# A change to a kernel

A Trainium2 kernel in Tile. Each change is traced through the code before it is run; then its result is given, and at the end why.

## The inputs

From the reference program:

~~~python
D_MODEL = 1024
BATCH = 1
SEQ = 1024
DEPTH = 1
MIX_WIDTH = D_MODEL
ATTN_WIDTH = MIX_WIDTH // 2
CONV_WIDTH = MIX_WIDTH - ATTN_WIDTH
HEAD_DIM = 64
N_HEADS = ATTN_WIDTH // HEAD_DIM
DILATED_PATTERNS = ((128, 1), (512, 4), (2048, 16))
CONV_KERNEL = 31
N_EXPERTS = 16
CAPACITY_FACTOR = 2
D_FF_EXPERT = 2816
ROPE_THETA = 10000.0
EPS = 1e-6
NEG_INF = -1e30
IN_COLS = 3 * ATTN_WIDTH + 2 * CONV_WIDTH
kernel_name = "hybrid_dilated_attn_conformer_ec_moe"
_drawn_inputs = setup_inputs
def setup_inputs(seed: int = 0) -> dict:
    key = jax.random.key(seed)
    ks = jax.random.split(key, 16)
    f32 = jnp.float32
    nrm = lambda k, shape, scale: jax.random.normal(k, shape, f32) * scale
    return {
        "x": jax.random.normal(ks[0], (BATCH, SEQ, D_MODEL), f32),
        "norm1_g": 1.0 + nrm(ks[1], (D_MODEL,), 0.02),
        "w_in": nrm(ks[2], (D_MODEL, IN_COLS), D_MODEL ** -0.5),
        "q_norm_g": 1.0 + nrm(ks[3], (HEAD_DIM,), 0.02),
        "k_norm_g": 1.0 + nrm(ks[4], (HEAD_DIM,), 0.02),
        "conv_dw_w": nrm(ks[5], (CONV_KERNEL, CONV_WIDTH), CONV_KERNEL ** -0.5),
        "conv_dw_b": nrm(ks[6], (CONV_WIDTH,), 0.01),
        "conv_ln_g": 1.0 + nrm(ks[7], (CONV_WIDTH,), 0.02),
        "conv_ln_b": nrm(ks[8], (CONV_WIDTH,), 0.01),
        "w_out": nrm(ks[9], (MIX_WIDTH, D_MODEL), MIX_WIDTH ** -0.5),
        "norm2_g": 1.0 + nrm(ks[10], (D_MODEL,), 0.02),
        "w_router": nrm(ks[11], (D_MODEL, N_EXPERTS), D_MODEL ** -0.5),
        "w1": nrm(ks[12], (N_EXPERTS, D_MODEL, D_FF_EXPERT), D_MODEL ** -0.5),
        "w3": nrm(ks[13], (N_EXPERTS, D_MODEL, D_FF_EXPERT), D_MODEL ** -0.5),
        "w2": nrm(ks[14], (N_EXPERTS, D_FF_EXPERT, D_MODEL), D_FF_EXPERT ** -0.5),
    }
def setup_inputs(seed=0):
    import zlib
    import numpy as np
    out = dict(_drawn_inputs(seed))
    spreads = {}
    factors = {'norm1_g': 4.393,
     'q_norm_g': 8.0,
     'k_norm_g': 8.0,
     'conv_dw_b': 5.033,
     'conv_ln_g': 4.456,
     'conv_ln_b': 8.0,
     'norm2_g': 3.995}
    for name, (base, spread) in spreads.items():
        noise = np.random.default_rng([zlib.crc32(name.encode()), seed]).standard_normal(out[name].shape)
        drawn = base * np.exp(spread * noise) if base else spread * noise
        out[name] = __import__('jax').numpy.asarray(drawn.astype(out[name].dtype))
    for name, factor in factors.items():
        out[name] = (out[name] * factor).astype(out[name].dtype)
    return out
~~~

## The kernel

This version passes the check below. Parts that the changes do not touch are left out, as marked.

~~~python
import itertools
import math
from collections import deque
from contextlib import ExitStack
from functools import partial
import numpy as np
import concourse.bass as bass
import concourse.tile as tile
from concourse import mybir
from concourse.masks import make_identity
F32 = mybir.dt.float32
F32R = mybir.dt.float32r
I32 = mybir.dt.int32
U32 = mybir.dt.uint32
BF16 = mybir.dt.bfloat16
AF = mybir.ActivationFunctionType
ALU = mybir.AluOpType
AX = mybir.AxisListType
P = 128
S = 1024
D = 1024
H = 8
HD = 64
NE = 16
CAP = 128
FF = 2816
EPS = 1e-6
NEG = -1.0e30
TAPS = 31
PADC = 15
VW = 130
NT = S // P
NTILE = 11
VTAPS = (13, 7)
GC = 0
DR = ([0, 1] * 6, 1, 5, 3, [0, 1] * 6)
LOADS = {1: 2, 4: 6}
FA, FQ, FV = (5, 6), ((7, 4, 1), (5, 4, 1)), (6, 6, 3, 0)
def build(ctx, tc, nc, I, out, dbg=None, stop=None):
    dbg = dbg or {}
    V, A, G, T = nc.vector, nc.scalar, nc.gpsimd, nc.tensor
    slots = ctx.enter_context(tc.tile_pool(name="slots", bufs=1))
    small = ctx.enter_context(tc.tile_pool(name="small", bufs=1))
    dram = ctx.enter_context(tc.tile_pool(name="dram", bufs=1, space=bass.MemoryType.DRAM))
    uid = [0]
    def nm(s):
        uid[0] += 1
        return f"{s}_{uid[0]}"
    def slot(i, shape, dt=F32, name="t"):
        return slots.tile([P] + list(shape), dt, tag=f"s{i}", name=nm(name))
    def wide(i, shape, dt=F32, name="b"):
        return slots.tile([P] + list(shape), dt, tag=f"b{i}", name=nm(name))
    def sm(shape, dt=F32, name="c", tag="", bufs=None):
        return small.tile(list(shape), dt, name=nm(name), tag=tag or nm(name), bufs=bufs)
    banks = {}
    def psS(name="S"):
        return banks["S"].tile([P, 2, 512], F32, tag="S", name=nm(name))
    def psA(name="A"):
        return banks["pool"].tile([P, 512], F32, tag="A", name=nm(name))
    def psB(name="B"):
        return banks["pool"].tile([P, 512], F32, tag="B", name=nm(name))
    def psC(name="C"):
        return banks["pool"].tile([P, 2, 512], F32, tag="C", name=nm(name))
    def psT(name="T"):
        return banks["pool"].tile([P, 512], F32, tag="T", name=nm(name))
    def psM(name="M"):
        return banks["pool"].tile([P, 512], F32, tag="M", name=nm(name))
    def psum_pool(name):
        return tc.tile_pool(name=name, bufs=2, space=bass.MemoryType.PSUM)
    def mm3(ps, xh, xl, wh, wl, start, stop_):
        T.matmul(ps, xh, wh, start=start, stop=False)
        T.matmul(ps, xh, wl, start=False, stop=False)
        T.matmul(ps, xl, wh, start=False, stop=stop_)
    def rsqrt(x, n, name):
        r = None
        for r in rsqrt_steps(x, n, name):
            pass
        return r
    def rsqrt_steps(x, n, name):
        r = sm([P, n], F32, name + "r", tag=name + "r", bufs=2)
        a = sm([P, n], F32, name + "a", tag=name + "a", bufs=2)
        V.tensor_scalar(a.bitcast(I32), x.bitcast(I32), 1, None, op0=ALU.logical_shift_right)
        yield r
        V.tensor_scalar(r.bitcast(I32), a.bitcast(I32), -1.0, float(0x5F3759DF), op0=ALU.mult, op1=ALU.add)
        for _ in range(3):
            yield r
            V.tensor_tensor(a, r, r, op=ALU.mult)
            yield r
            V.scalar_tensor_tensor(a, a, -0.5, x, op0=ALU.mult, op1=ALU.mult)
            yield r
            V.scalar_tensor_tensor(r, a, 1.5, r, op0=ALU.add, op1=ALU.mult)
        yield r
    ident = sm([P, P], F32, "ident")
    make_identity(nc, ident)
    g1 = sm([P, 8], F32, "g1")
    A.dma_start(g1, I["g1"])
    cw = sm([P, 4, TAPS + 3], F32, "cw")
    A.dma_start(cw, I["convc"])
    lnh = sm([P, 4, 2], F32, "lnh")
    V.tensor_scalar(lnh, cw[:, :, TAPS + 1:TAPS + 3], 0.5, None, op0=ALU.mult)
    gq = sm([P, 2, HD], F32, "gq", tag="stat")
    A.dma_start(gq, I["qkg"].partition_broadcast(P))
    def load_raw(src, s, name):
        r = slot(s, [2048], F32, name)
        nc.sync.dma_start(r, src)
        return r
    def split(raw, hi, lo):
        A.activation(hi, raw, AF.Copy)
        V.tensor_tensor(lo, raw, hi.bitcast(F32), op=ALU.subtract)
    g2t = sm([P, 8], F32, "g2t")
    A.dma_start(g2t, I["g2t"])
    wrr = sm([P, 8, NE], F32, "wrr")
    A.dma_start(wrr, I["w_router"])
    wr = sm([P, 8, 2, NE], F32R, "wr")
    def router_weights():
        V.tensor_tensor(wrr, wrr, g2t[:, :, None].to_broadcast([P, 8, NE]), op=ALU.mult)
        split(wrr, wr[:, :, 0], wr[:, :, 1])
    order = ExitStack()
    pools = ExitStack()
    banks["S"] = pools.enter_context(psum_pool("pss"))
    banks["pool"] = order.enter_context(psum_pool("psz"))
    x_v = I["x"].rearrange("(t p) d -> p t d", p=P)
    xT_v = I["xT"].rearrange("(j p) s -> p j s", p=P)
    raw_ab = {0: slot(8, [2048], F32, "rawab")}
    nc.sync.dma_start(raw_ab[0][:, 0:1024], I["w_ab"][0, :, 0:1024])
    xr = [slot(20 + i, [2, 1024], F32, "xr") for i in range(4)]
    xw = [wide(i, [2, 2, 1024], F32, "xs") for i in range(2)]
    xs = [xw[i // 2][:, i % 2] for i in range(4)]
    for half in range(2):
        c = slice(512 * half, 512 * half + 512)
        for j in range(0, 8, 2):
            nc.sync.dma_start(xr[j // 2][:, :, c], xT_v[:, j:j + 2, c])
        if half == 0:
            nc.sync.dma_start(raw_ab[0][:, 1024:2048], I["w_ab"][0, :, 1024:2048])
    raw_ab[1] = slot(9, [2048], F32, "rawab")
    for t in range(0, NT, 2):
        nc.sync.dma_start(xs[t // 2], x_v[:, t:t + 2])
        if t >= 4:
            c = slice(1024 * (t == 6), 1024 + 1024 * (t == 6))
            nc.sync.dma_start(raw_ab[1][:, c], I["w_ab"][1, :, c])
    def split_ab(i):
        raw = raw_ab[i] if i in raw_ab else load_raw(I["w_ab"][i], 8 + i % 2, "rawab")
        wh = slot(10 + 2 * (i % 2), [2, 8, P], F32R, "wabh")
        wl = slot(11 + 2 * (i % 2), [2, 8, P], F32R, "wabl")
        rv = raw.rearrange("p (a j c) -> p a j c", a=2, j=8)
        for a in range(2):
            split(rv[:, a], wh[:, a], wl[:, a])
        return wh, wl
    hT = [slot(j, [2, 1024], F32R, "hT") for j in range(8)]
    def split_h(half):
        c = slice(512 * half, 512 * half + 512)
        for j in range(8):
            src = xr[j // 2][:, j % 2, c]
            A.activation(hT[j][:, 0, c], src, AF.Copy, scale=g1[:, j:j + 1])
            V.scalar_tensor_tensor(hT[j][:, 1, c], src, g1[:, j:j + 1], hT[j][:, 0, c].bitcast(F32),
                                   op0=ALU.mult, op1=ALU.subtract)
    wab = {0: split_ab(0)}
    split_h(0)
    split_h(1)
    ss = sm([P, 8], F32, "ss")
    for t in range(NT):
        xt = xs[t // 2][:, t % 2]
        if t % 2:
            junk = sm([P, 1024], F32, "junk", tag="tmp4", bufs=1)
            A.activation(junk, xt, AF.Square, accum_out=ss[:, t:t + 1])
        else:
            junk = slot(13, [1024], F32, "junk")
            V.tensor_tensor_reduce(junk, xt, xt, scale=1.0, scalar=0.0, op0=ALU.mult, op1=ALU.add,
                                   accum_out=ss[:, t:t + 1])
    ms = sm([P, 8], F32, "ms")
    V.tensor_scalar(ms, ss, 1.0 / D, EPS, op0=ALU.mult, op1=ALU.add)
    rx = rsqrt(ms, 8, "rx")
    epsr = sm([P, 2, 8], F32, "epsr")
    V.tensor_scalar(epsr[:, 0], ms, HD * EPS, None, op0=ALU.mult)
    V.tensor_scalar(epsr[:, 1], ms, EPS, None, op0=ALU.mult)
    wab[1] = split_ab(1)
    rbc = slot(22, [1024], F32, "rbc")
    for half in range(2):
        pt = (psC("rb") if half == 0 else pt)
        for t in range(4):
            T.transpose(pt[:, half, t * P:(t + 1) * P], rx[:, 4 * half + t:4 * half + t + 1].to_broadcast([P, P]), ident)
        A.activation(rbc[:, 512 * half:512 * half + 512], pt[:, half], AF.Copy)
    UW = S + 2 * PADC
    u2 = [slot(18 + i, [2, UW], F32, "u") for i in range(2)]
    for i in range(4):
        G.memset(u2[i // 2][:, i % 2, 0:PADC], 0.0)
        G.memset(u2[i // 2][:, i % 2, PADC + S:], 0.0)
    acc2 = [slot(20 + i, [2, 1024], F32, "acc") for i in range(2)]
    def tap(E, out, acc, i, k):
        uv = u2[i // 2][:, i % 2, k:k + S]
        if acc is None:
            E.tensor_scalar(out, uv, cw[:, i, k:k + 1], cw[:, i, TAPS:TAPS + 1] if k == 0 else 0.0,
                            op0=ALU.mult, op1=ALU.add)
        else:
            E.scalar_tensor_tensor(out, uv, cw[:, i, k:k + 1], acc, op0=ALU.mult, op1=ALU.add)
    def taps(i, n, np_):
        ps = psC("cv").rearrange("p a b -> p (a b)")
        acc = acc2[i // 2][:, i % 2]
        for k in range(n):
            to = ps if k < np_ else acc
            tap(V, to, to if k else None, i, k)
            if k + 1 == np_:
                A.activation(acc, ps, AF.Copy)
            yield
    def taps_pool(i, k0, out, tmp):
        for k in range(k0, TAPS):
            if k == k0:
                tap(G, out, None, i, k)
            else:
                tap(G, tmp, None, i, k)
                G.tensor_tensor(out, out, tmp, op=ALU.add)
    conv = iter(())
    def fill(n):
        for _ in range(n):
            next(conv, None)
    def load_pieces(c):
        return [load_raw(I["w_qkv"][c, jh], 8 + jh, "rawqkv").rearrange("p (j c) -> p j c", j=4) for jh in range(2)]
    def piece_hi(raw, i):
        w = slot(10 + i, [2, 2, 512], F32R, "wqkv")
        A.activation(w[:, 0], raw[i // 2][:, 2 * (i % 2):2 * (i % 2) + 2], AF.Copy)
        return w
    def piece_lo(raw, i, w):
        V.tensor_tensor(w[:, 1], raw[i // 2][:, 2 * (i % 2):2 * (i % 2) + 2], w[:, 0].bitcast(F32), op=ALU.subtract)
    order2 = ExitStack()
    order2.enter_context(tc.manual_schedule(
        engines={mybir.EngineType.DVE, mybir.EngineType.PE, mybir.EngineType.Activation}))
    for i in range(4):
        wh, wl = wab[i]
        pab = [psC("pb") if i == 1 else psS("pb"), psS("pa")]
        for a, half in ((0, 0), (1, 0), (0, 1), (1, 1)) if i == 0 else ((0, 0), (0, 1), (1, 0), (1, 1)):
                c = slice(512 * half, 512 * half + 512)
                for j in range(8):
                    mm3(pab[a][:, half], wh[:, a, j], wl[:, a, j], hT[j][:, 0, c], hT[j][:, 1, c],
                        j == 0, j == 7)
        sg = sm([P, 2, 512], F32, "sg", tag="tmp4", bufs=1)
        uv = u2[i // 2][:, i % 2]
        if 0 < i < 3:
            wab[i + 1] = split_ab(i + 1)
        if i == 3:
            raw = load_pieces(0)
            w = []
            for k in range(2):
                w.append(piece_hi(raw, k))
                piece_lo(raw, k, w[k])
        fill(FA[0])
        for half in range(2):
            c = slice(512 * half, 512 * half + 512)
            V.tensor_tensor(sg[:, half], pab[0][:, half], rbc[:, c], op=ALU.mult)
            A.activation(sg[:, half], sg[:, half], AF.Sigmoid)
        fill(FA[1])
        for half in range(2):
            c = slice(512 * half, 512 * half + 512)
            V.tensor_tensor(sg[:, half], sg[:, half], rbc[:, c], op=ALU.mult)
        for half in range(2):
            V.tensor_tensor(uv[:, PADC + 512 * half:PADC + 512 * half + 512], pab[1][:, half], sg[:, half],
                            op=ALU.mult)
        if i < 3:
            conv = itertools.chain(conv, taps(i, *((TAPS, TAPS) if i < 2 else VTAPS)))
    vs = dram.tile([S + P, H * VW], F32, name="vs")
    zrow = slot(23, [H * VW], F32, "zrow")
    G.memset(zrow, 0.0)
    nc.sync.dma_start(vs[0:64, :], zrow[0:64])
    nc.sync.dma_start(vs[S + 64:S + 128, :], zrow[0:64])
    rope = slot(23, [4, NT, HD], F32, "rope")
    nc.sync.dma_start(rope[:, 0:2], I["rope"])
    for i in (1, 0):
        gb = gq[:, i, None, :].to_broadcast([P, NT, HD])
        G.tensor_tensor(rope[:, 2 * i], rope[:, 0], gb, op=ALU.mult)
        for h0, h1 in ((0, 32), (32, 0)):
            gs = gq[:, i, None, h1:h1 + 32].to_broadcast([P, NT, 32])
            G.tensor_tensor(rope[:, 2 * i + 1, :, h0:h0 + 32], rope[:, 1, :, h0:h0 + 32], gs, op=ALU.mult)
    qkb = [wide(i, [2, NT, 2, P], F32, "qkb") for i in range(2)]
    def z_pair(ps, tp, w):
        for j in range(8):
            wj = w[j // 2]
            for k in range(2):
                tok = slice((2 * tp + k) * P, (2 * tp + k + 1) * P)
                mm3(ps[:, k], hT[j][:, 0, tok], hT[j][:, 1, tok], wj[:, 0, j % 2], wj[:, 1, j % 2], j == 0, j == 7)
    for k in range(2, 4):
        w.append(piece_hi(raw, k))
        piece_lo(raw, k, w[k])
    def rotate(c, tp, yt, s2):
        yh = yt.rearrange("p k (h d) -> p (k h) d", d=HD)
        for k in range(2):
            t = 2 * tp + k
            V.tensor_scalar(s2[:, 8 * k:8 * k + 8], s2[:, 8 * k:8 * k + 8], 1.0 if c == 0 else 1.0 / HD,
                            epsr[:, c, t:t + 1], op0=ALU.mult, op1=ALU.add)
        yield
        r = None
        for r in rsqrt_steps(s2, 16, "rqk"):
            yield
        V.tensor_tensor(yh, yh, r[:, :, None].to_broadcast([P, 16, HD]), op=ALU.mult)
        yield
        y4 = yt.rearrange("p k (h d) -> p k h d", d=HD)
        t2 = sm([P, 2, H, HD], F32, "t2", tag="tmp4", bufs=1)
        tt = slice(2 * tp, 2 * tp + 2)
        for h0, h1 in ((0, 32), (32, 0)):
            V.tensor_tensor(t2[:, :, :, h0:h0 + 32], y4[:, :, :, h1:h1 + 32],
                            rope[:, 2 * c + 1, tt, None, h0:h0 + 32].to_broadcast([P, 2, H, 32]), op=ALU.mult)
        yield
        V.tensor_tensor(y4, y4, rope[:, 2 * c, tt, None, :].to_broadcast([P, 2, H, HD]), op=ALU.mult)
        yield
        for i in range(2):
            V.tensor_tensor(qkb[i][:, :, tt, c].rearrange("p a k d -> p k a d"),
                            yt.rearrange("p k (a d) -> p k a d", a=4)[:, :, 2 * i:2 * i + 2],
                            t2.rearrange("p k (a e) d -> p k a (e d)", a=4)[:, :, 2 * i:2 * i + 2], op=ALU.add)
    def mix(steps, others):
        others = list(others)
        n = 0
        for _ in steps:
            n += 1
            while others and others[0][0] <= n:
                others.pop(0)[1]()
        for _, f in others:
            f()
    yt2 = slot(22, [2, 2, 512], F32, "yt")
    before = None
    for c in range(2):
        raw = load_pieces(c + 1)
        for tp in range(4):
            ps = psS("pqk")
            z_pair(ps, tp, w)
            if tp == 3:
                w = [piece_hi(raw, k) for k in range(4)]
                piece_lo(raw, 0, w[0])
            yt = yt2[:, tp % 2]
            A.activation(yt, ps, AF.Copy)
            s2 = sm([P, 16], F32, "s2", tag="s2", bufs=2)
            yh = yt.rearrange("p k (h d) -> p (k h) d", d=HD)
            for kh in range(16):
                A.activation(sm([P, HD], F32, "sq", tag="sq", bufs=1), yh[:, kh], AF.Square,
                             accum_out=s2[:, kh:kh + 1])
            if tp == 3:
                others = [(n, partial(piece_lo, raw, k, w[k])) for k, n in ((1, 12), (2, 13), (3, 99))]
            else:
                others = [(3 * n, partial(fill, 1)) for n in range(FQ[c][tp])]
            mix(rotate(*before) if before is not None else (), others)
            before = c, tp, yt, s2
    QQ = slot(23, [2, 1024], F32R, "QQ")
    KK = [None, None]
    stg = [None, None]
    def stage(hp, which, halves, bank):
        if halves[0] == 0:
            stg[which] = slot(8 + which, [2, 1024], F32R, "stg")
        for i, half in enumerate(halves):
            for t in range(4):
                T.transpose(bank[i][:, t * P:(t + 1) * P], qkb[hp // 2][:, hp % 2, 4 * half + t, which], ident)
        for i, half in enumerate(halves):
            c = slice(512 * half, 512 * half + 512)
            A.activation(stg[which][:, 0, c], bank[i], AF.Copy)
            V.tensor_tensor(stg[which][:, 1, c], bank[i], stg[which][:, 0, c].bitcast(F32), op=ALU.subtract)
    def stage_half(hp, which, half):
        stage(hp, which, (half,), [psM("st")])
    def spread(k2, which):
        rows = slice(64 * k2, 64 * k2 + 64)
        for i in range(2):
            to = slice(64 * i, 64 * i + 64)
            if which == 0:
                nc.sync.dma_start(QQ[to, k2].bitcast(F32), stg[0][rows, i].bitcast(F32))
            else:
                nc.sync.dma_start(KK[k2][to].bitcast(F32), stg[1][rows].bitcast(F32))
    vst = slot(22, [2, H, VW], F32R, "vst")
    for c, b in ((HD, 1.0), (VW - 1, 0.0)):
        A.activation(vst[:, :, :, c], rope[:, 0, 0:2, 0:H], AF.Copy, scale=0.0, bias=b)
    for tp in range(4):
        ps = psS("pv")
        z_pair(ps, tp, w)
        if tp == 0:
            mix(rotate(*before), [(3 * n, partial(fill, 1)) for n in range(FV[tp])])
        for k in range(2):
            t = 2 * tp + k
            pv = ps[:, k].rearrange("p (h d) -> p h d", d=HD)
            A.activation(vst[:, k, :, 0:HD], pv, AF.Copy, scale=rx[:, t:t + 1])
        for k in range(2):
            t = 2 * tp + k
            pv = ps[:, k].rearrange("p (h d) -> p h d", d=HD)
            V.scalar_tensor_tensor(vst[:, k, :, HD + 1:VW - 1], pv, rx[:, t:t + 1], vst[:, k, :, 0:HD].bitcast(F32),
                                   op0=ALU.mult, op1=ALU.subtract)
            nc.sync.dma_start(vs[64 + t * P:64 + (t + 1) * P, :],
                              vst[:, k].bitcast(F32).rearrange("p h d -> p (h d)"))
        if tp < 2 and stop != "z":
            bank = psC("st")
            stage(0, tp, (0, 1), [bank[:, 0], bank[:, 1]])
            if tp == 0:
                spread(0, 0)
                spread(1, 0)
        if tp > 0:
            fill(FV[tp])
    spare = u2[0][:, 0, 0:S]
    taps_pool(3, 0, acc2[1][:, 1], spare)
    taps_pool(2, VTAPS[0], spare, sm([P, S], F32, "tap", tag="tmp4", bufs=1))
    def conv_sum():
        assert next(conv, None) is None
        G.tensor_tensor(acc2[1][:, 0], acc2[1][:, 0], spare, op=ALU.add)
    if stop == "z":
        fill(TAPS * 3)
        conv_sum()
    order.close()
    banks["pool"] = pools.enter_context(psum_pool("psx"))
    if "qk" in dbg:
        for c in range(2):
            for a in range(4):
                nc.sync.dma_start(dbg["qk"][:, c, :, a * P:(a + 1) * P], qkb[a // 2][:, a % 2, :, c])
    if "acc" in dbg:
        for i in range(2):
            nc.sync.dma_start(dbg["acc"][:, 2 * i:2 * i + 2], acc2[i])
    if stop == "z":
        order2.close()
        pools.close()
        return
    OW = HD + 2
    KK = [slot(1 + i, [2, 1024], F32R, "KK") for i in range(2)]
    VA = slot(3, [2, 8, VW], F32R, "VA")
    VL = sm([P, 2, VW], F32R, "VL", tag="VL")
    mo = slot(4, [3 * 256 + 2 * NT * OW], F32, "mo")
    masks = mo[:, 0:3 * 256].rearrange("p (a k) -> p a k", a=3)
    nc.sync.dma_start(masks, I["masks"])
    VB = slot(5, [2, 8, VW], F32R, "VB")
    SP = [slot(6 + i, [2, 4, 256], F32, "SP") for i in range(2)]
    PT = [slot(10 + i, [2, 4, 2, P], F32R, "pT") for i in range(2)]
    O = slot(12, [2, NT, 2, HD], F32, "O")
    OB = mo[:, 3 * 256:].rearrange("p (k t c) -> p k t c", k=2, c=OW)
    OBn = slot(13, [2, 2, NT, OW], F32, "ob")
    stat = sm([P, NT, 2, H], F32, "stat", tag="stat")
    obs = dram.tile([S, H * OW], F32, name="obs")
    obs_v = obs.rearrange("(b p r) c -> p r b c", b=2, r=4)
    obs_n = obs.rearrange("(t p) c -> p t c", p=P)
    vs_a = vs.rearrange("(c p) w -> p c w", p=P)
    vs_b = vs[64:64 + S].rearrange("(b p r) w -> p r b w", b=2, r=4)
    small_ops = deque()
    def drip(k=1, late=True):
        while k and small_ops and (late or small_ops[0][1] != "late"):
            small_ops[0][1] = next(small_ops[0][0], "end")
            if small_ops[0][1] == "end":
                small_ops.popleft()
            else:
                k -= 1
    def drain():
        while small_ops:
            drip()
    units = [(h, grp, q4) for h in range(H) for grp in (1, 0) for q4 in range(2)]
    NU = len(units)
    V.memset(SP[0][:, 1, 0, 0:64], 0.0)
    V.memset(SP[1][:, 1, 3, 192:256], 0.0)
    def load_v(h):
        k2 = h % 2
        for r in range(4):
            nc.sync.dma_start(VB[:, k2, 2 * r:2 * r + 2].bitcast(F32), vs_b[:, r, :, h * VW:(h + 1) * VW])
        nc.sync.dma_start(VA[:, k2].bitcast(F32), vs_a[:, 0:8, h * VW:(h + 1) * VW])
        nc.sync.dma_start(VL[:, k2].bitcast(F32), vs_a[:, 8, h * VW:(h + 1) * VW])
    def keys(b):
        lo, hi = max(0, b * P - 64), min(S, b * P + 192)
        off = lo - (b * P - 64)
        return lo, hi, slice(off, off + hi - lo)
    def scores(n):
        h, grp, q4 = units[n]
        k2 = h % 2
        Qh, Kh, Kl = QQ[:, k2], KK[k2][:, 0], KK[k2][:, 1]
        ps = psS("sc").rearrange("p a (b k) -> p (a b) k", b=2)
        for i in range(4):
            b = 4 * q4 + i
# ... lines 462 to 465 left out
            else:
# ... lines 467 to 469 left out
                kl = Kl.rearrange("p (t r) -> p r t", r=4)[:, r]
                c = slice(0, 256)
            T.matmul(ps[:, i, c], q, kh, start=True, stop=False)
            T.matmul(ps[:, i, c], q, kl, start=False, stop=True)
        return ps
    def highest(n):
        h, grp, q4 = units[n]
        t = slice(4 * q4, 4 * q4 + 4)
        return stat[:, t, 1, h] if grp == 0 else OB[:, h % 2, t, HD + 1]
    def maxima(n, ps):
        h, grp, q4 = units[n]
        s, st = SP[n % 2][:, (n // 2) % 2], highest(n)
        for i in range(4):
            b = 4 * q4 + i
            c, mk = (keys(b)[2], masks[:, 0]) if grp == 0 else (slice(0, 256), masks[:, 1 + b % 2])
            V.tensor_tensor_reduce(s[:, i, c], ps[:, i, c], mk[:, c], scale=1.0, scalar=-3.0e38, op0=ALU.add,
                                   op1=ALU.max, accum_out=st[:, i:i + 1])
            drip(1, False)
        ng = sm([P, 4], F32, "ng", tag="ng", bufs=4)
        V.tensor_scalar(ng, st, -1.0, None, op0=ALU.mult)
        return ng
    def exponentials(n, ng):
        h, grp, q4 = units[n]
        s = SP[n % 2][:, (n // 2) % 2]
        for i in range(4):
            c = keys(4 * q4 + i)[2] if grp == 0 else slice(0, 256)
            A.activation(s[:, i, c], s[:, i, c], AF.Exp, bias=ng[:, i:i + 1])
    def turned(n):
        s, pt = SP[n % 2][:, (n // 2) % 2], PT[n % 2]
        tp = [psT("pp") for _ in range(2)]
        ph = [pt[:, 0, 2 * ii:2 * ii + 2].rearrange("p i c q -> p (i c q)") for ii in range(2)]
        for ii in range(2):
            for i in range(2):
                for c in range(2):
                    T.transpose(tp[ii][:, (2 * i + c) * P:(2 * i + c + 1) * P],
                                s[:, 2 * ii + i, c * P:(c + 1) * P], ident)
            A.activation(ph[ii], tp[ii], AF.Copy)
            V.tensor_tensor(pt[:, 1, 2 * ii:2 * ii + 2].rearrange("p i c q -> p (i c q)"), tp[ii],
                            ph[ii].bitcast(F32), op=ALU.subtract)
# ... lines 509 to 511 left out
        k2, pt = h % 2, PT[n % 2]
# ... lines 513 to 533 left out
    def wide4(po):
        x = po[:, 0:HD + 1]
        return bass.AP(x.tensor, x.offset, [x.ap[0], (VW, 4), (1, HD + 1)])
    def gathered(n, po):
        h, grp, q4 = units[n]
        t = slice(4 * q4, 4 * q4 + 4)
        if grp == 0:
            dst = O[:, (h // 2) % 2, t, h % 2]
            A.activation(dst, wide4(po)[:, :, 0:HD], AF.Copy)
            V.tensor_copy(stat[:, t, 0, h], wide4(po)[:, :, HD])
        else:
            dst = OB[:, h % 2, t, 0:HD + 1]
            A.activation(dst, wide4(po), AF.Copy)
        lo = po[:, 0:3 * VW].rearrange("p (i d) -> p i d", i=3)[:, :, HD + 1:VW - 1]
        V.tensor_tensor(dst[:, 0:3, 0:HD], lo, dst[:, 0:3, 0:HD], op=ALU.add)
        if grp == 1 and q4 == 1:
            hw = slice(h * OW, (h + 1) * OW)
            for r in range(4):
                nc.sync.dma_start(obs_v[:, r, :, hw], OB[:, h % 2, 2 * r:2 * r + 2])
            nc.sync.dma_start(OBn[:, (h // 2) % 2, h % 2], obs_n[:, :, hw])
    attnT = [None, None]
    def mixT(c, half):
        if c >= 4:
            x = convT[2 * half + c % 4 // 2][:, c % 2]
        else:
            if attnT[half] is None:
                attnT[half] = wide(half, [4, 2, 512], F32R, "attnT")
            x = attnT[half][:, c]
        return x[:, 0], x[:, 1]
    def join(hp, E):
        a_ = sm([P, 4, 2, NT], F32, "jn", tag="jn", bufs=2)
        A_ = stat[:, :, :, 2 * hp:2 * hp + 2].rearrange("p t a h -> p a h t")
        B_ = OBn[:, hp % 2, :, :, HD:OW].rearrange("p h t a -> p a h t")
        V.tensor_tensor(a_[:, 0], A_[:, 1], B_[:, 1], op=ALU.max)
        yield
        V.tensor_tensor(a_[:, 1], A_[:, 1], a_[:, 0], op=ALU.subtract)
        yield
        V.tensor_tensor(a_[:, 2], B_[:, 1], a_[:, 0], op=ALU.subtract)
        yield "late"
        A.activation(a_[:, 1:3], a_[:, 1:3], AF.Exp)
        yield
        V.tensor_tensor(a_[:, 0], a_[:, 1], A_[:, 0], op=ALU.mult)
        yield
        V.tensor_tensor(a_[:, 3], a_[:, 2], B_[:, 0], op=ALU.mult)
        yield
        V.tensor_tensor(a_[:, 0], a_[:, 0], a_[:, 3], op=ALU.add)
        yield
        V.reciprocal(a_[:, 3], a_[:, 0])
        yield
        V.tensor_tensor(a_[:, 1], a_[:, 1], a_[:, 3], op=ALU.mult)
        yield
        V.tensor_tensor(a_[:, 2], a_[:, 2], a_[:, 3], op=ALU.mult)
        yield
        o = O[:, hp % 2].rearrange("p t h d -> p h t d")
        bn = OBn[:, hp % 2, :, :, 0:HD]
        E.tensor_tensor(o, o, a_[:, 1, :, :, None].to_broadcast([P, 2, NT, HD]), op=ALU.mult)
        E.tensor_tensor(bn, bn, a_[:, 2, :, :, None].to_broadcast([P, 2, NT, HD]), op=ALU.mult)
        E.tensor_tensor(o, o, bn, op=ALU.add)
    def attn_turned(hp, half):
        pt = psM("aT")
        for t in range(4):
            T.transpose(pt[:, t * P:(t + 1) * P], O[:, hp % 2, 4 * half + t].rearrange("p h d -> p (h d)"), ident)
        xh, xl = mixT(hp, half)
        A.activation(xh, pt, AF.Copy)
        V.tensor_tensor(xl, pt, xh.bitcast(F32), op=ALU.subtract)
    xn = [slot(18 + i, [4, 512], F32, "xn") for i in range(2)]
    bst, mv = sm([P, NT, 6], F32, "bst"), sm([P, NT, 2], F32, "mv")
    def conv_tokens(t):
        pt, x_ = psM("cn"), xn[t // 4][:, t % 4]
        for i in range(4):
            T.transpose(pt[:, i * P:(i + 1) * P], acc2[i // 2][:, i % 2, t * P:(t + 1) * P], ident)
        A.activation(x_, pt, AF.Copy)
        V.bn_stats(bst[:, t], x_)
        V.bn_aggr(mv[:, t], bst[:, t])
    def conv_norm(half):
        ve = sm([P, 4], F32, "ve", tag="ve", bufs=2)
        V.tensor_scalar(ve, mv[:, 4 * half:4 * half + 4, 1], 1.0, EPS, op0=ALU.mult, op1=ALU.add)
        yield
        r = None
        for r in rsqrt_steps(ve, 4, "rl"):
            yield
        nb = sm([P, 4], F32, "nb", tag="nb", bufs=2)
        V.tensor_tensor(nb, mv[:, 4 * half:4 * half + 4, 0], r, op=ALU.mult)
        yield
        V.tensor_scalar(nb, nb, -1.0, None, op0=ALU.mult)
        for t in range(4):
# ... lines 620 to 623 left out
    def conv_turned(i, half):
# ... lines 625 to 629 left out
        pt = psM("cb")
        for t in range(4):
            T.transpose(pt[:, t * P:(t + 1) * P], xn[half][:, t, i * P:(i + 1) * P], ident)
        th, cv = cvs[0][:, 0], cvs[0][:, 1]
        A.activation(th, pt, AF.Tanh, scale=lnh[:, i, 0:1], bias=lnh[:, i, 1:2])
        A.activation(cv, pt, AF.Identity, scale=lnh[:, i, 0:1], bias=lnh[:, i, 1:2])
        V.scalar_tensor_tensor(cv, th, 1.0, cv, op0=ALU.add, op1=ALU.mult)
    def conv_split(i, half):
        xh, xl = mixT(4 + i, half)
        A.activation(xh, cvs[0][:, 1], AF.Copy)
        V.tensor_tensor(xl, cvs[0][:, 1], xh.bitcast(F32), op=ALU.subtract)
    wo = {}
    def load_wo(u_, s_raw):
        wo[u_] = [load_raw(I["w_out"][u_], s_raw, "rawwo").rearrange("p (j c) -> p j c", j=2)]
    def split_wo(u_, jj, s_hi, s_lo, E):
        if jj == 0:
            wo[u_] = [slot(s_hi, [2, 1024], F32R, "woh"), slot(s_lo, [2, 1024], F32R, "wol")] + wo[u_]
        hi, lo, raw = wo[u_]
        A.activation(hi[:, jj], raw[:, jj], AF.Copy)
        E.tensor_tensor(lo[:, jj], raw[:, jj], hi[:, jj].bitcast(F32), op=ALU.subtract)
    extra = {}
    def later(f, *args):
        small_ops.append([f(*args), None])
    def at(n, f, *args):
        extra.setdefault(n, []).append((f, args))
    for hp in range(3):
        for i in range(4):
            at(max(8 * hp - 2 + i, i // 2), stage_half, hp + 1, i // 2, i % 2)
        at(8 * hp + 9, later, join, hp, G)
        for half in range(2):
# ... lines 660 to 706 left out
        for half in range(2):
            attn_turned(3, half)
        for i, half in ((2, 0), (3, 0), (0, 1), (1, 1), (2, 1), (3, 1)):
# ... lines 710 to 722 left out
    HW = D + NE
# ... lines 724 to 733 left out
    h2s = dram.tile([S, HW], F32, name="h2s")
# ... lines 735 to 738 left out
    def largest(i):
        c = top[:, 2 * P * i:2 * P * (i + 1)]
        for k in range(CAP // 8):
            m8 = best[i][:, 8 * k:8 * k + 8]
            V.max(m8, c)
            yield
            if k + 1 < CAP // 8:
                V.match_replace(c, m8, c, -1.0)
                yield
    def join_best(a, b):
        x, y = both
        V.tensor_tensor(x, a, b[:, ::-1], op=ALU.max)
        yield
        for k in range(7):
            d = CAP >> (k + 1)
            to = a if k == 6 else y
            v, w = (z.rearrange("p (n h d) -> p n h d", h=2, d=d) for z in (x, to))
            V.tensor_tensor(w[:, :, 0], v[:, :, 0], v[:, :, 1], op=ALU.max)
            yield
            V.tensor_tensor(w[:, :, 1], v[:, :, 0], v[:, :, 1], op=ALU.min)
            yield
            x, y = to, x
    out_v = out.rearrange("(t p) d -> p t d", p=P)
# ... lines 762 to 766 left out
    ORDER = (0, 1, 4, 5, 2, 6, 7, 3)
    class Token:
        def __init__(self, t):
            self.t, self.xt, self.h2, self.h2T = t, xt2[:, t % 2], h22[:, t % 2], h2T2[t % 2]
            nc.sync.dma_start(self.xt, x_v[:, t])
            self.ps = [psA("wo"), psB("wo")]
        def product(self, k0, k1):
            half_t, tt = self.t // 4, self.t % 4
            tok = slice(tt * P, (tt + 1) * P)
            for k in range(k0, k1):
                half, i, a = k // 24, k % 24 // 3, k % 3
                c = ORDER[i]
                wh, wl = wo[c // 2][:2]
                xh, xl = mixT(c, half_t)
                n_ = slice(512 * half, 512 * half + 512)
                w_ = wl[:, c % 2, n_] if a == 1 else wh[:, c % 2, n_]
                T.matmul(self.ps[half], (xl if a == 2 else xh)[:, tok], w_, start=i == 0 and a == 0,
                         stop=i == 7 and a == 2)
        def residual(self, half):
            n_ = slice(512 * half, 512 * half + 512)
            V.tensor_tensor(self.xt[:, n_], self.ps[half], self.xt[:, n_], op=ALU.add)
            if half:
                nc.sync.dma_start(out_v[:, self.t], self.xt)
        def squares(self):
            A.activation(self.h2[:, 0:D], self.xt, AF.Square, accum_out=ss2[:, self.t:self.t + 1])
        def turned(self, q):
            pt = psT("hT2")
            for j in range(4):
                T.transpose(pt[:, j * P:(j + 1) * P], self.xt[:, (4 * q + j) * P:(4 * q + j + 1) * P], ident)
            hh, hl = (self.h2T[:, i, 4 * q:4 * q + 4].rearrange("p j t -> p (j t)") for i in range(2))
            A.activation(hh, pt, AF.Copy)
            if self.t == NT - 1:
                V.tensor_tensor(hl, pt, hh.bitcast(F32), op=ALU.subtract)
            else:
                A.activation(xf, pt, AF.Copy)
                G.tensor_tensor(hl, xf, hh.bitcast(F32), op=ALU.subtract)
        def norm(self):
            ms2 = sm([P, 1], F32, "ms2", tag="ms2", bufs=2)
            V.tensor_scalar(ms2, ss2[:, self.t:self.t + 1], 1.0 / D, EPS, op0=ALU.mult, op1=ALU.add)
            for n, self.r in enumerate(rsqrt_steps(ms2, 1, "rh")):
                drip(DR[0][n] if self.t < NT - 1 else DR[4][n])
        def scaled(self):
            A.activation(self.h2[:, 0:D], self.xt, AF.Copy, scale=self.r)
            G.tensor_tensor(self.h2[:, 0:D], self.h2[:, 0:D], g2, op=ALU.mult)
        def router(self):
            pr = psM("pr")
            for j in range(8):
                w_ = wr[:, j].rearrange("p a e -> p (a e)")
                T.matmul(pr[0:2 * NE, 0:P], w_, self.h2T[:, 0, j], start=(j == 0), stop=False)
                T.matmul(pr[0:2 * NE, 0:P], w_, self.h2T[:, 1, j], start=False, stop=(j == 7))
            self.lT = sm([2 * NE, P], F32, "lT", tag="lT", bufs=2)
            A.activation(self.lT, pr[0:2 * NE, 0:P], AF.Copy)
        def softmax(self):
            pl = psM("pl")
            T.transpose(pl[:, 0:2 * NE], self.lT, ident[0:2 * NE, 0:2 * NE])
            lg = sm([P, NE], F32, "lg", tag="lg", bufs=2)
            sc = sm([P, 4], F32, "rsc", tag="rsc", bufs=2)
# ... lines 824 to 832 left out
            V.reciprocal(sc[:, 3:4], sc[:, 2:3])
            V.tensor_scalar(self.afr, af[:, :, None].to_broadcast([P, NE, NT]), sc[:, 3:4], None, op0=ALU.mult)
            G.tensor_copy(afall[:, :, self.t], self.afr[:, :, 0])
            self.scaled()
            G.tensor_copy(self.h2[:, D:HW], self.afr[:, :, 0])
            nc.sync.dma_start(h2s[self.t * P:(self.t + 1) * P, :], self.h2)
        def spread(self):
            pa = psM("pa")
            T.transpose(pa[:, 0:P], self.afr.rearrange("p e g -> p (e g)"), ident)
            A.activation(top[:, self.t * P:(self.t + 1) * P], pa[:, 0:P], AF.Copy)
    XT = (0, 11)
    HL = [(9, 22), (1, 18), (23, 2)]
    RAW = ["b1", 20, 21, "b2", "b3", 6, 7, 3, 10, 19, 5, "b0", 4]
    FIRST = [19, 5, "b0", "b1", 20, 21, "b2", "b3", 6, 7, 11, 3, 10, 19, 5, "b0", 4]
    nexp = NE if stop is None else 0 if stop == "route" else int(stop[1:])
    stream = []
    for e in range(nexp):
        for c in range(7):
# ... lines 851 to 854 left out
            if p_ is None and e:
                stream.append(("w2", e - 1, 10))
            elif p_ is not None and p_ < 5:
                stream += [("w2", e, 2 * p_), ("w2", e, 2 * p_ + 1)]
    if nexp:
        stream.append(("w2", nexp - 1, 10))
    raws, parts, wides = {}, {}, {}
    def load_to(n):
        for i in range(len(raws), min(n, len(stream))):
            nme, e, k = stream[i]
            s_ = FIRST[i] if i < len(FIRST) else RAW[(i - len(FIRST)) % len(RAW)]
            if isinstance(s_, str):
                a, b = int(s_[1:]) // 2, int(s_[1:]) % 2
                if i < len(FIRST) and not b and a not in wides:
                    wides[a] = wide(a, [2, 2048], F32, "raww")
                raws[i] = wides[a][:, b]
                nc.sync.dma_start(raws[i], I[nme][e, k])
            else:
                raws[i] = load_raw(I[nme][e, k], s_, "rw")
    def split_weight(i, E):
        a, b = HL[i % len(HL)]
        wh = slot(a, [2048], F32R, "wh")
        wl = slot(b, [2048], F32R, "wl")
        for hf in range(2):
            c = slice(1024 * hf, 1024 * hf + 1024)
            A.activation(wh[:, c], raws[i][:, c], AF.Copy)
            E.tensor_tensor(wl[:, c], raws[i][:, c], wh[:, c].bitcast(F32), op=ALU.subtract)
        parts[i] = wh, wl
    used = [0]
    def weight(key):
        i = used[0]
        used[0] += 1
        assert stream[i] == key
        load_to(i + 1)
        if i not in parts:
            split_weight(i, V)
        return parts.pop(i)
# ... lines 892 to 952 left out
    G.tensor_copy(before_b, before_t)
    G.tensor_tensor(to_b, same_e[:, None, :].to_broadcast([P, NT, P]), is_t[:, :, None].to_broadcast([P, NT, P]),
                    op=ALU.mult)
    pw = psM("pw")
    T.transpose(pw[:, 0:P], afall.rearrange("p e t -> p (e t)"), ident)
    A.activation(W, pw[:, 0:P], AF.Copy)
    load_to(len(FIRST) - 4)
    for i in range(min(3, len(stream))):
# ... lines 961 to 963 left out
    for _ in largest(3):
        next(joins, None)
    for _ in joins:
        pass
    order2.close()
    pools.close()
# ... lines 970 to 993 left out
    V.tensor_tensor(pos, run[:, 0], gt, op=ALU.mult)
    rows = psC("rows").rearrange("p a b -> p (a b)")
    for t in range(NT):
        T.matmul(rows[:, t * P:(t + 1) * P], to_b[:, t], pos, start=True, stop=True)
# ... lines 998 to 1002 left out
    fm = sm([P, NT, 16], F32, "fm")
    V.tensor_tensor(fm, ff[:, None, :].to_broadcast([P, NT, 16]), is_t[:, :, None].to_broadcast([P, NT, 16]),
                    op=ALU.mult)
    pg = psM("pg")
# ... lines 1007 to 1020 left out
    def gather(e):
        xe = xy[:, 0:HW]
        G.indirect_dma_start(out=xe, out_offset=None, in_=h2s[:, :],
                             in_offset=bass.IndirectOffsetOnAxis(ap=idx[:, e:e + 1], axis=0))
        return xe
    def transposed(e, xe):
        xT = slot(XT[e % 2], [2, 8, P], F32R, "xTe")
        for q in range(2):
            pt = psT("xeT")
            for j in range(4):
                T.transpose(pt[:, j * P:(j + 1) * P], xe[:, (4 * q + j) * P:(4 * q + j + 1) * P], ident)
            hh = xT[:, 0, 4 * q:4 * q + 4].rearrange("p j t -> p (j t)")
            A.activation(hh, pt, AF.Copy)
            V.tensor_tensor(xT[:, 1, 4 * q:4 * q + 4].rearrange("p j t -> p (j t)"), pt, hh.bitcast(F32),
                            op=ALU.subtract)
        G.tensor_copy(gate[:, e:e + 1], xe[:, D + e:D + e + 1])
        return xT
    def width(c):
        return 512 if c < 5 else 256
    def up(ps, nme, e, c, xT):
        w = width(c)
        for jh in range(2 if c < 5 else 1):
            wh, wl = weight((nme, e, 2 * c + jh))
            nj = 2048 // w
            for jj in range(nj):
                j = nj * jh + jj
                n_ = slice(jj * w, (jj + 1) * w)
                mm3(ps[:, 0:w], xT[:, 0, j], xT[:, 1, j], wh[:, n_], wl[:, n_], j == 0, j == 7)
    def h_turned(h, c):
        w = width(c)
        pt = psT("hT")
        for k in range(w // P):
            T.transpose(pt[:, k * P:(k + 1) * P], h[:, k * P:(k + 1) * P], ident)
        hT_ = hts[:, (c % 2)]
        hh = hT_[:, 0, 0:w // P].rearrange("p j t -> p (j t)")
        A.activation(hh, pt[:, 0:w], AF.Copy)
        V.tensor_tensor(hT_[:, 1, 0:w // P].rearrange("p j t -> p (j t)"), pt[:, 0:w], hh.bitcast(F32),
                        op=ALU.subtract)
        return hT_
    def down(py, hT_, e, c):
        for kk in range(0, width(c) // P, 2):
            u_ = 2 * c + kk // 2
            wh, wl = weight(("w2", e, u_))
            for k in range(2):
                f = 2 * u_ + k
                for half in range(2):
                    n_ = slice(k * 1024 + half * 512, k * 1024 + half * 512 + 512)
                    mm3(py[half], hT_[:, 0, kk + k], hT_[:, 1, kk + k], wh[:, n_], wl[:, n_],
                        f == 0, f == FF // P - 1)
    def store(py, e):
        ys = xy[:, HW:HW + D]
        for half in range(2):
            V.tensor_scalar(ys[:, 512 * half:512 * half + 512], py[half], gate[:, e:e + 1], None, op0=ALU.mult)
        G.indirect_dma_start(out=out[:, :], out_offset=bass.IndirectOffsetOnAxis(ap=idx[:, e:e + 1], axis=0),
                             in_=ys, in_offset=None, compute_op=ALU.add)
# ... lines 1076 to 1078 left out
    for e in range(nexp):
        py = [psM("y"), psM("y")]
        for c in range(6):
            w = width(c)
            pa, pb = psA("w1"), psB("w3")
            up(pa, "w1", e, c, xT)
            if pend is not None:
                hT_ = h_turned(*pend[:2])
            sg = sg2[:, c % 2]
            A.activation(sg[:, 0:w], pa[:, 0:w], AF.Silu)
            up(pb, "w3", e, c, xT)
            V.tensor_tensor(sg[:, 0:w], pb[:, 0:w], sg[:, 0:w], op=ALU.mult)
            if pend is not None:
                _, pc, ppy, pe = pend
# ... lines 1093 to 1102 left out
    sg, c, py, e = pend
# ... lines 1104 to 1106 left out
def layouts(inputs):
    f = {k: np.asarray(v) for k, v in inputs.items()}
    c = np.ascontiguousarray
    L = {}
# ... lines 1111 to 1139 left out
    same = (e[:, None] == e[None, :])
# ... lines 1141 to 1153 left out
def kernel(**inputs):
# ... lines 1155 to 1157 left out
    L = layouts(inputs)
    aps, arrays = {}, {}
    for k, a in L.items():
        arrays[f"in_{k}"] = a
        aps[k] = nc.dram_tensor(f"in_{k}", a.shape, mybir.dt.from_np(a.dtype), kind="ExternalInput").ap()
    out = nc.dram_tensor("out_0_dram", (1, S, D), F32, kind="ExternalOutput").ap()
# ... lines 1164 to 1169 left out
~~~

## The check

Each version is built for the chip and then run in the instruction-level simulator with its race detector on. The run must end, and the outputs must be finite and agree with the reference within bounds. A version can fail by a data race, a semaphore race, a deadlock, NaN or inf, wrong values, a read of memory that it has not written, or a refusal by the build. The simulator fills memory that was never written with NaN and refuses most reads of bytes that still belong to an earlier tile. Tile gives a tile its slot at its first write; tiles of one tag take their slots in the order in which the code first writes them, while other ready work may be reordered; a deadlock over slots is found when the kernel is built.

## Change 1, to the kernel above

~~~diff
--- before.py
+++ after.py
@@ -143,9 +143,10 @@
         wh = slot(10 + 2 * (i % 2), [2, 8, P], F32R, "wabh")
         wl = slot(11 + 2 * (i % 2), [2, 8, P], F32R, "wabl")
         rv = raw.rearrange("p (a j c) -> p a j c", a=2, j=8)
+        wab[i] = wh, wl
         for a in range(2):
             split(rv[:, a], wh[:, a], wl[:, a])
-        return wh, wl
+            yield
     hT = [slot(j, [2, 1024], F32R, "hT") for j in range(8)]
     def split_h(half):
         c = slice(512 * half, 512 * half + 512)
@@ -154,11 +155,16 @@
             A.activation(hT[j][:, 0, c], src, AF.Copy, scale=g1[:, j:j + 1])
             V.scalar_tensor_tensor(hT[j][:, 1, c], src, g1[:, j:j + 1], hT[j][:, 0, c].bitcast(F32),
                                    op0=ALU.mult, op1=ALU.subtract)
-    wab = {0: split_ab(0)}
+    wab = {}
+    for _ in split_ab(0):
+        pass
     split_h(0)
     split_h(1)
     ss = sm([P, 8], F32, "ss")
+    early = split_ab(1)
     for t in range(NT):
+        if t == 6:
+            next(early)
         xt = xs[t // 2][:, t % 2]
         if t % 2:
             junk = sm([P, 1024], F32, "junk", tag="tmp4", bufs=1)
@@ -173,13 +179,15 @@
     epsr = sm([P, 2, 8], F32, "epsr")
     V.tensor_scalar(epsr[:, 0], ms, HD * EPS, None, op0=ALU.mult)
     V.tensor_scalar(epsr[:, 1], ms, EPS, None, op0=ALU.mult)
-    wab[1] = split_ab(1)
+    for _ in early:
+        pass
     rbc = slot(22, [1024], F32, "rbc")
-    for half in range(2):
-        pt = (psC("rb") if half == 0 else pt)
-        for t in range(4):
-            T.transpose(pt[:, half, t * P:(t + 1) * P], rx[:, 4 * half + t:4 * half + t + 1].to_broadcast([P, P]), ident)
-        A.activation(rbc[:, 512 * half:512 * half + 512], pt[:, half], AF.Copy)
+    def norms_out():
+        for half in range(2):
+            for t in range(4):
+                T.transpose(rb[:, half, t * P:(t + 1) * P], rx[:, 4 * half + t:4 * half + t + 1].to_broadcast([P, P]),
+                            ident)
+            A.activation(rbc[:, 512 * half:512 * half + 512], rb[:, half], AF.Copy)
     UW = S + 2 * PADC
     u2 = [slot(18 + i, [2, UW], F32, "u") for i in range(2)]
     for i in range(4):
@@ -224,18 +232,33 @@
     order2 = ExitStack()
     order2.enter_context(tc.manual_schedule(
         engines={mybir.EngineType.DVE, mybir.EngineType.PE, mybir.EngineType.Activation}))
+    def z_ab(i, pab, parts_):
+        wh, wl = wab[i]
+        for a, half in parts_:
+            c = slice(512 * half, 512 * half + 512)
+            for j in range(8):
+                mm3(pab[a][:, half], wh[:, a, j], wl[:, a, j], hT[j][:, 0, c], hT[j][:, 1, c], j == 0, j == 7)
+    pab_next = [psS("pb"), psS("pa")]
+    rb = psC("rb")
     for i in range(4):
-        wh, wl = wab[i]
-        pab = [psC("pb") if i == 1 else psS("pb"), psS("pa")]
-        for a, half in ((0, 0), (1, 0), (0, 1), (1, 1)) if i == 0 else ((0, 0), (0, 1), (1, 0), (1, 1)):
-                c = slice(512 * half, 512 * half + 512)
-                for j in range(8):
-                    mm3(pab[a][:, half], wh[:, a, j], wl[:, a, j], hT[j][:, 0, c], hT[j][:, 1, c],
-                        j == 0, j == 7)
+        pab = pab_next
+        if i == 0:
+            z_ab(0, pab, ((0, 0), (1, 0), (0, 1), (1, 1)))
+            pab_next = [psC("pb")]
+            z_ab(1, pab_next, ((0, 0),))
+            norms_out()
+        else:
+            if i == 1:
+                pab.append(psS("pa"))
+                z_ab(1, pab, ((0, 1), (1, 0), (1, 1)))
+            else:
+                pab = [psS("pb"), psS("pa")]
+                z_ab(i, pab, ((0, 0), (0, 1), (1, 0), (1, 1)))
         sg = sm([P, 2, 512], F32, "sg", tag="tmp4", bufs=1)
         uv = u2[i // 2][:, i % 2]
         if 0 < i < 3:
-            wab[i + 1] = split_ab(i + 1)
+            for _ in split_ab(i + 1):
+                pass
         if i == 3:
             raw = load_pieces(0)
             w = []
~~~

### Trace

1. The diff, hunk by hunk.
 - Hunk 1: `split_ab` becomes a generator. It stores `wab[i] = wh, wl` before the splits and yields after each `a`. Tags s10 to s13.
 - Hunk 2: `wab = {}`; `split_ab(0)` is run through; `early = split_ab(1)`; `next(early)` runs at `t == 6` in the squares loop.
 - Hunk 3: the rest of `early` runs after `epsr`; the `rb` transposes and copies move into `norms_out`. PSUM tag C, slot tag s22 (`rbc`).
 - Hunk 4: `z_ab` replaces the inline matmuls; `pab_next`, `rb = psC("rb")`; for i = 1 the product is cut around `norms_out`; `split_ab(i + 1)` is drained by a loop. PSUM tags S and C.

2. Names in hunk 1. Does `wab` exist when the generator body runs? A generator body starts at its first `next`, and `wab = {}` stands before `for _ in split_ab(0)`. `split_ab(0)` reads `raw_ab[0]`, takes s10 and s11 and fills both halves `a` = 0, 1. The loop exhausts it, so both halves are written before `split_h`. Closed by `for _ in split_ab(0): pass`.

3. Tags for i = 1. `wh = slot(10 + 2 * (i % 2), ...)` gives tag s12 and `wl = slot(11 + 2 * (i % 2), ...)` gives tag s13. The pool is `slots` with `bufs=1`, so each tag has one slot. Size of `wl`: 2 x 8 x 128 x 4 = 8192 bytes per partition.

4. The squares loop by hand. t = 0: even, `junk = slot(13, [1024], F32, "junk")`, again tag s13, written by `V.tensor_tensor_reduce`. t = 1: odd, tag tmp4. t = 2 and t = 4: a new `junk` on s13 each, freed after its one writer. The `else` branch is outside the hunks and so unchanged.

5. t = 6. `next(early)` runs first. It computes a = 0: `A.activation(hi, raw, AF.Copy)` writes s12, and `V.tensor_tensor(lo, raw, ...)` writes `wl[:, 0]`. That is the first write of `wl`, so `wl` holds s13 from there, after the `junk` of t = 4 is freed. Then t = 6 is even, and the loop makes one more `junk` on s13, whose first write is the `tensor_tensor_reduce` for `ss[:, 6:7]`. Code order on tag s13 is therefore junk(0), junk(2), junk(4), wl(1), junk(6). In the old order `split_ab(1)` came after all junk tiles.

6. Question: when is `wl(1)` freed? A tile is released after all its accessors. They are the `a` = 0 split, the `a` = 1 split after `epsr`, and the matmuls of `z_ab(1, ...)`, where `mm3` has `T.matmul(ps, xh, wl, ...)` in which its `xl` parameter, and so `wl[:, a, j]`, is the stationary operand of the third matmul. The parts are `((0, 0),)` and then `((0, 1), (1, 0), (1, 1))`. So junk(6) waits for the last of these.

7. What do those matmuls wait for? Part (1, 0) writes `psS("pa")` of i = 1. Tag S has `bufs=2`, and both are held by `pb` and `pa` of i = 0. The first to go free is `pb`, after `V.tensor_tensor(sg[:, half], pab[0][:, half], rbc[:, c], ...)` for both halves. That reads `rbc`, written in `norms_out` from `rb`, which is transposed from `rx`. `rx` comes from `rsqrt(ms, 8, "rx")`, and `ms` is computed from the whole of `ss`, column 6 included.

8. The chain closes on itself: the reduce of t = 6 needs s13; s13 needs the end of `z_ab(1)`; that needs an S slot; the S slot needs `rbc`; `rbc` needs `rx`, `ms` and `ss[:, 6]`, which the reduce of t = 6 writes. Can another order undo it? The PE order adds a second closure: under `manual_schedule` the transposes of `norms_out`, which need `rx`, stand before part (0, 1) of `z_ab(1)`. Tags are first written in code order, so junk(6) cannot precede `wl(1)`. Nothing in the chain is optional.

9. Does the `a` = 1 split matter to the cycle? It needs only `raw_ab[1]` and the tiles `wh` and `wl`, so it could run; but the release still wants the matmuls. The cycle stands without it.

10. Hunk 4, banks. `rb = psC("rb")` is named before `psC("pb")` but written after it, so `pb` takes the first C slot and `rb` the second. Each C or S tile is two banks, 2 x 512 x 4 bytes, and there are two of each tag: 4 + 4 = 8 banks. The open group of part (0, 0) lies in bank 0 of `pb` and ends at j = 7 before the transposes begin; the transposes go to the two banks of `rb`. The Trainium skill's PSUM page says `first_mm` clears bits over one bank only, so `pb` keeps its sums. Closed.

11. The third C tile is `cv` of `taps(0)`, first written in `fill(FA[0])` at i = 1. It needs the `rb` slot, freed by the second `A.activation(rbc[...], rb[:, half], AF.Copy)`, which is earlier in the code. This closes as far as order goes.

12. `split_ab(2)` at i = 1 takes s10 and s11 after the matmuls of `z_ab(0)`, which stand earlier on PE; `split_ab(3)` at i = 2 takes s12 and s13 after `z_ab(1)`. Each is drained by its `for` loop before `z_ab(i + 1)` reads it. `wab[1]` is complete by `for _ in early: pass`. `rbc` on s22 follows `xr[2]`, whose last readers are in `split_h`. No further fault shows.

13. Weighing. Every order that honours the tag order meets the wait of step 8, so it is certain rather than possible, and it comes before any output. The forecast is that the build finds the slot cycle: `junk` of t = 6 waits for s13 behind `wl` of block 1, whose readers wait for the norm that this `junk`'s instruction produces.

Verdict before the run: it deadlocks (chance of passing: 4 in 100).

### Result

The version deadlocked.

~~~text
DeadlockException: Deadlock detected!
Tile junk_44_174 (needed by I-175, InstCustomDveAnt from kernel.py::174) is waiting for a slot of tag 's13' of pool 'slots' (bufs=1); all of that tag's slots are held by wabl_43_171.
Tile rawqkv_77_683 (needed by I-684, InstDMACopy from kernel.py::105) is waiting for a slot of tag 's8' of pool 'slots' (bufs=1); all of that tag's slots are held by rawab_64_430.
Tile rawqkv_78_685 (needed by I-686, InstDMACopy from kernel.py::105) is waiting for a slot of tag 's9' of pool 'slots' (bufs=1); all of that tag's slots are held by rawab_71_557.
Tile mo_285_2009 (needed by I-2010, InstDMACopy from kernel.py::440) is waiting for a slot of tag 's4' of pool 'slots' (bufs=1); all of that tag's slots are held by hT_28_115.
If the tiles on a line above must be live at the same time, raise bufs= for their tag or give some of them another tag.
  line 1187, in kernel: with tile.TileContext(nc) as tc:
~~~

## Trying a fix

Steps 4 to 8 found this fault: `junk_44_174`, the reduce output of t = 6, waits for `s13`, held by `wabl_43_171`. The lines for `s8`, `s9` and `s4` are later work stuck behind it. A repair has to take the even `junk` off `s13`; `s18` is unused until `u2`.

~~~diff
--- before.py
+++ after.py
@@ -171,5 +171,5 @@
             A.activation(junk, xt, AF.Square, accum_out=ss[:, t:t + 1])
         else:
-            junk = slot(13, [1024], F32, "junk")
+            junk = slot(18, [1024], F32, "junk")
             V.tensor_tensor_reduce(junk, xt, xt, scale=1.0, scalar=0.0, op0=ALU.mult, op1=ALU.add,
                                    accum_out=ss[:, t:t + 1])
~~~

The reduce of t = 6 then needs only `xs[3]` and `s18`, so `ss`, `rx` and `rbc` no longer wait for the end of `z_ab(1)`. `junk` takes 4096 bytes where `u2` already takes 8432, so no space is added. The memsets of `u2[0]` now follow four reduces that wait only for loads. The remaining risk is the C order `pb`, `rb`, `cv`, which needs `cv` to get the freed `rb` slot. Chance of passing: 88 in 100.

The patched version passed the check.

The run confirms that the build ends without the slot cycle and that the patched version passes the whole check in the simulator; it was not run on a chip. The patch cures the fault and keeps every hunk of the change, though no hunk was tested alone. It gives up an overlap: the `G.memset` lines of `u2[0]` now wait for the last even `junk` on `s18`. The try's sentence that a repair has to take the even `junk` off `s13` is too strong: running `next(early)` at `t == 7` would also put every even `junk` before `wl` on `s13`, which was not tried.

## Why change 1 failed

The order is from the check's text: tiles of one tag are first written in code order. The first `Tile` line of the message shows the wait: with `bufs=1` the later one has no slot until the earlier is released. In the original kernel `wab[1] = split_ab(1)` stood after the squares loop and after `rx`, so no `junk` followed `wl` on its tag.

On a chip. The build stops while the instructions are being ordered, so no program exists and nothing reaches a chip.

The trace in hindsight. Step 6 quotes the wrong line: `T.matmul(ps, xh, wl, ...)` is the second matmul of `mm3`, while the one with `xl`, and so `wl[:, a, j]`, as stationary operand is the third, `T.matmul(ps, xl, wh, ...)`; the readers it lists are still right. Steps 5 to 8 decided it. Step 9 is also borne out: `rawab_71_557`, the raw tile of block 3, already holds `s9`, so the raw tile of block 1 had been released, which needs the `a` = 1 split done. The PSUM and later-slot doubts of steps 10 to 12 were left open by a build that stopped; the patched version keeps those lines unchanged, and it passed the check. No step rested on left-out lines.

To carry over. When a change moves a tile's first write earlier, list the tiles of the same tag that are first written after it in code order and must wait for its slot, and check that no instruction that writes one of them produces something that any access to the moved tile needs, directly or through a chain of waits.
